# A change to a kernel

A Trainium2 kernel in raw Bass. Each change is traced through the code before it is run; then its result is given, and at the end why.

## The inputs

From the reference program:

~~~python
D_MODEL = 1024
BATCH = 1
SEQ = 256
DEPTH = 2
CHUNK = 64
N_A_LAYERS = max(1, DEPTH // 2)
N_B_LAYERS = DEPTH - N_A_LAYERS
N_HEADS = 16
HEAD_DIM = D_MODEL // N_HEADS
Q_BLOCK = 128
CONV_K = 31
N_EXPERTS = 16
N_GROUPS = 4
EXPERTS_PER_GROUP = N_EXPERTS // N_GROUPS
TOP_K = 2
D_EXPERT = D_MODEL
MOE_BLOCK = 256
ALPHA = (2.0 * DEPTH) ** 0.25
BETA = (8.0 * DEPTH) ** -0.25
LN_EPS = 1e-5
kernel_name = "yoco_conformer_fox_grouped_moe_deepnorm"
_drawn_inputs = setup_inputs
def setup_inputs(seed: int = 0) -> dict:
    key = jax.random.key(seed)
    ks = jax.random.split(key, 32)
    D, H, F, E = D_MODEL, N_HEADS, D_EXPERT, N_EXPERTS
    f32 = jnp.float32
    def nrm(i, shape, scale):
        return jax.random.normal(ks[i], shape, f32) * scale
    w_kvf = jnp.concatenate([
        nrm(20, (D, D), D ** -0.5),
        nrm(21, (D, D), BETA * D ** -0.5),
        nrm(22, (D, H), 0.1 * D ** -0.5)], axis=1)
    return {
        "x": nrm(0, (BATCH, SEQ, D), 1.0),
        "c": nrm(1, (BATCH, D), 1.0),
        "w_ada": nrm(2, (DEPTH, D, 6 * D), 0.1 * D ** -0.5),
        "b_ada": nrm(3, (DEPTH, 6 * D), 0.01),
        "ln_mix_g": 1.0 + nrm(4, (DEPTH, D), 0.02),
        "ln_mix_b": nrm(5, (DEPTH, D), 0.02),
        "ln_ffn_g": 1.0 + nrm(6, (DEPTH, D), 0.02),
        "ln_ffn_b": nrm(7, (DEPTH, D), 0.02),
        "w_pw1": nrm(8, (N_A_LAYERS, D, 2 * D), D ** -0.5),
        "b_pw1": nrm(9, (N_A_LAYERS, 2 * D), 0.01),
        "w_dw": nrm(10, (N_A_LAYERS, CONV_K, 1, D), CONV_K ** -0.5),
        "b_dw": nrm(11, (N_A_LAYERS, D), 0.01),
        "conv_ln_g": 1.0 + nrm(12, (N_A_LAYERS, D), 0.02),
        "conv_ln_b": nrm(13, (N_A_LAYERS, D), 0.02),
        "w_pw2": nrm(14, (N_A_LAYERS, D, D), BETA * D ** -0.5),
        "b_pw2": nrm(15, (N_A_LAYERS, D), 0.01),
        "w_ada_kv": nrm(16, (D, 2 * D), 0.1 * D ** -0.5),
        "b_ada_kv": nrm(17, (2 * D,), 0.01),
        "w_kvf": w_kvf,
        "b_f": 1.0 + 4.0 * jax.random.uniform(ks[23], (H,), f32),
        "w_q": nrm(24, (N_B_LAYERS, D, D), D ** -0.5),
        "w_o": nrm(25, (N_B_LAYERS, D, D), BETA * D ** -0.5),
        "router_w": nrm(26, (D, E), D ** -0.5),
        "router_b": nrm(27, (E,), 0.01),
        "w_gate": nrm(28, (DEPTH, E, D, F), D ** -0.5),
        "w_up": nrm(29, (DEPTH, E, D, F), D ** -0.5),
        "w_down": nrm(30, (DEPTH, E, F, D), BETA * F ** -0.5),
    }
def setup_inputs(seed=0):
    import zlib
    import numpy as np
    out = dict(_drawn_inputs(seed))
    spreads = {}
    factors = {'b_pw1': 3.617, 'conv_ln_g': 3.615, 'b_ada_kv': 4.046}
    for name, (base, spread) in spreads.items():
        noise = np.random.default_rng([zlib.crc32(name.encode()), seed]).standard_normal(out[name].shape)
        drawn = base * np.exp(spread * noise) if base else spread * noise
        out[name] = __import__('jax').numpy.asarray(drawn.astype(out[name].dtype))
    for name, factor in factors.items():
        out[name] = (out[name] * factor).astype(out[name].dtype)
    return out
~~~

## The kernel

This version passes the check below. Parts that the changes do not touch are left out, as marked.

~~~python
import collections
import math
from contextlib import ExitStack
import concourse.bass as bass
from concourse import mybir
F32 = mybir.dt.float32
I32 = mybir.dt.int32
ALU = mybir.AluOpType
ACT = mybir.ActivationFunctionType
AX = mybir.AxisListType
P = 128
BANK = 512
# ... lines 13 to 17 left out
def trunk_kernel(nc, x, c, w_ada, b_ada, ln_mix_g, ln_mix_b, ln_ffn_g, ln_ffn_b,
# ... lines 19 to 21 left out
    DEPTH, E, D, F = w_gate.shape
    SEQ = x.shape[1]
    TAPS = w_dw.shape[1]
    HEADS = b_f.shape[0]
    HD = D // HEADS
    GROUPS, PER = 4, 4
    TT = SEQ // P
    KD = D // P
    KH = KD // 2
# ... lines 31 to 33 left out
    assert (D, F, TT, HD, E, DEPTH) == (1024, 1024, 2, 64, GROUPS * PER, 2)
    QUART = D // STRIPS
    NC = QUART // P
# ... lines 37 to 42 stand in the diff
    SHIFTED = SEQ + 4 * (FOURS - 1)
    ADA_G = 4
    L_ADA0_G0 = 0
    L_PW1 = L_ADA0_G0 + ADA_G
    L_ADA0_G1 = L_PW1 + 4
    L_PW2 = L_ADA0_G1 + ADA_G
    L_ADA0_G2 = L_PW2 + 2
    L_ADAKV = L_ADA0_G2 + ADA_G
    L_MOE0 = L_ADAKV + ADA_G
    L_ADA1_G1 = L_MOE0 + 6 * E
    L_WK = L_ADA1_G1 + ADA_G
    L_WV = L_WK + 2
    L_ADA1_G0 = L_WV + 2
    L_WQ = L_ADA1_G0 + ADA_G
    L_WO = L_WQ + 2
    L_ADA1_G2 = L_WO + 2
    L_MOE1 = L_ADA1_G2 + ADA_G
# ... lines 60 to 62 left out
    BY_VECTOR = range(L_ADA1_G0, L_ADA1_G0 + ADA_G)
    home, earlier, due, opens = [], [], [], {}
# ... lines 65 to 76 left out
        earlier.append(None if i in opens else last_in.get(s))
# ... lines 78 to 104 left out
    with ctx:
        def sb(name, shape, dt=F32):
            return ctx.enter_context(nc.sbuf_tensor(name, shape, dt))
        def sem(name):
            return ctx.enter_context(nc.semaphore(name))
# ... lines 110 to 112 left out
        xs = sb("xs", [P, TT, D])
        hs = sb("hs", [P, TT, D])
        work = sb("work", [P, 7168 + KD * SEQ])
        hT = work[:, 7168:7168 + KD * SEQ].rearrange("p (k t) -> p k t", k=KD)
        rows = sb("rows", [P, BANK])
        colv = sb("colv", [P, KD, NROWS])
        cact = sb("cact", [P, KD])
# ... lines 120 to 123 left out
        ident = sb("ident", [P, P])
        before = sb("before", [P, P])
# ... lines 126 to 128 left out
        lncol = sb("lncol", [P, 8, KD])
        rescol = sb("rescol", [P, 4, KD])
        row_or_one = sb("row_or_one", [P, P])
        warm = sb("warm", [P, 1])
# ... lines 133 to 140 left out
        negm = sb("negm", [P, TT])
        stats = sb("stats", [P, TT, STRIPS, 6])
        mv = sb("mv", [P, TT, 2])
        rstd = sb("rstd", [P, TT])
# ... lines 145 to 206 left out
        rT = xs[:, :, :].rearrange("p t d -> p (t d)").rearrange("p (k t) -> p k t", k=KD)
# ... lines 208 to 214 left out
        PS = ctx.enter_context(nc.psum_tensor("PS", [P, 8, BANK], F32))
        B_GATE, B_UP, B_Y, B_M = 4, 5, 6, 7
# ... lines 217 to 234 left out
        rT_ready = sem("rT_ready")
# ... lines 236 to 255 left out
        n_half = sem("n_half")
        XT_begun = sem("XT_begun")
        x_kept = sem("x_kept")
        ada_done = sem("ada_done")
        ada_added = sem("ada_added")
        spread = sem("spread")
# ... lines 262 to 268 stand in the diff
        conv_summed = sem("conv_summed")
        conv_stacked = sem("conv_stacked")
        mean_done = sem("mean_done")
# ... lines 272 to 356 left out
        def by_chunk(a):
            return a.rearrange("s (h p k) -> s h k p", h=2, k=KH)
        def sums_chunks(t, h):
            tile = PS[:, 2 * h:2 * h + 2, QUART * t:QUART * (t + 1)]
            return tile.rearrange("s b (p k) -> s b p k", k=KH)
        def hs_chunks(t, h):
            tile = hs[:, t, h * HALF:(h + 1) * HALF]
            return tile.rearrange("s (k b p) -> s b p k", b=2, k=KH)
        def chunks(tile, t):
            return tile[:, t, :].rearrange("s (h k p) -> s h k p", h=2, k=KH)
        def stacks(i):
            tile = hflat[:, i * D:(i + 1) * D] if i < 2 else colrows
            return tile.rearrange("p (g m c) -> p g m c", g=4, c=32)
# ... lines 370 to 376 stand in the diff
        block = ctx.enter_context(nc.Block())
        @block.sync
        def _(sp):
            def load(index, source):
                if index in opens:
                    sp.wait_ge(logits_parted, 2 * opens[index] + 2)
                elif earlier[index] is not None:
# ... lines 384 to 407 left out
            sp.dma_start(cact[:, :], c.rearrange("o (p k) -> (o p) k", p=P)).then_inc(c_in, 16)
# ... lines 409 to 424 left out
        def _(pool):
            pool.memset(rows[:, :], 0.0).then_inc(rows_zeroed, 1)
            pool.wait_ge(rows_zeroed, 1)
            pool.memset(rows[ONE_ROW:ONE_ROW + 1, :], 1.0).then_inc(rows_zeroed, 1)
            pool.wait_ge(rows_zeroed, 2)
            pool.memset(ident[:, :], 0.0).then_inc(consts, 1)
# ... lines 431 to 458 left out
            pool.tensor_copy(row_or_one[:, :], ident[:, :]).then_inc(consts, 1)
# ... lines 460 to 462 left out
            for s in range(4):
                pool.tensor_copy(lane[32 * s:32 * s + 32, :], ident[32 * s:32 * s + 32, 32 * s:32 * s + 32]).then_inc(consts, 1)
# ... lines 465 to 467 left out
            pool.wait_ge(h_turned, 4)
# ... lines 469 to 483 left out
            def affine(to, gain, offset, scale, shift):
                pool.tensor_tensor(acol[:, to, 0, :], lncol[:, gain, :], mcol[:, scale[0], scale[1], :], ALU.mult).then_inc(acol_part, 1)
                pool.tensor_tensor(acol[:, to, 1, :], lncol[:, offset, :], mcol[:, scale[0], scale[1], :], ALU.mult).then_inc(acol_part, 1)
# ... lines 487 to 506 left out
            affine(OF_KV, FFN_G, FFN_B, (ROW_KV, 1), (ROW_KV, 0))
# ... lines 508 to 513 left out
        def _(act):
            def load_rows(row, src):
                act.dma_start(rows[row:row + src.shape[0], :], src).then_inc(rows_in, 16)
            for t in range(TT):
                act.dma_start(xs[:, t, :], x[0, t * P:(t + 1) * P, :]).then_inc(x_in, 16)
            act.wait_ge(c_in, 16)
            act.activation(cact[:, :], cact[:, :], ACT.Silu).then_inc(c_acted, 1)
            act.wait_ge(rows_zeroed, 2)
            for l in range(DEPTH):
# ... lines 523 to 529 stand in the diff
            for r in range(4):
                act.dma_start(brow[32 * r:32 * r + 1, :], b_pw2).then_inc(brow_in, 16)
            act.wait_ge(c_acted, 1)
            act.activation(warm[:, :], cact[:, 0:1], ACT.Sigmoid)
            turned = [0]
            def copy_hT(scale, shift, ready=None):
                if ready is not None:
                    act.wait_ge(acol_ready, ready)
                for b in (0, 2):
                    act.wait_ge(h_turned, 4 * turned[0] + b + 1)
# ... lines 540 to 546 stand in the diff
                cols[0] += 1
                act.wait_ge(col_done, cols[0])
                n = end - first
                act.activation(mcol[:, first:end, :, :].rearrange("p r v k -> p (r v k)").rearrange("p (r q j) -> p j q r", q=4, j=4),
                               PS[:, bank, 0:16 * n].rearrange("p (j q r) -> p j q r", j=4, q=4), ACT.Copy).then_inc(col_copied, 1)
            def keep_g2(l):
                act.wait_ge(g2_spread, l + 1)
                act.activation(g2b, PS[:, (7, 6)[l], BANK - QUART:BANK], ACT.Copy).then_inc(g2_kept, 1)
            norms = [0]
            def layer_norm_root(*columns_of):
                l, of_moe = divmod(norms[0] // TT, 2)
                if not of_moe:
                    act.wait_ge(y_ready, l + 1)
                    for t in range(TT):
                        act.activation(hs[:, t, :], PS[:, 2 * t:2 * t + 2, :].rearrange("p b n -> p (b n)"),
                                       ACT.Copy).then_inc(y_read, 1)
                for t in range(TT):
                    act.wait_ge(ln_var, norms[0] + 1)
                    act.activation(rstd[:, t:t + 1], mv[:, t, 1:2], ACT.Sqrt, bias=eps[:, 0:1]).then_inc(ln_sd, 1)
                    norms[0] += 1
                if norms[0] < 2 * TT * DEPTH:
# ... lines 568 to 591 stand in the diff
                def hidden_of(n, j):
                    act.wait_ge(gate_done, n)
                    act.activation(hh, gate_ps, ACT.Silu).then_inc(sil_ready, 1)
                    take_x(n + 1)
                    act.wait_ge(hh_turned, n)
                    act.activation(hhT_all[:, bass.ds(j * QUART, QUART)], hhT_ps, ACT.Copy).then_inc(hhT_kept, 1)
                def result_of(n, j):
                    act.wait_ge(hhT_kept, n + 1)
                    act.wait_ge(yb_copied, n)
                    act.activation(hhT.rearrange("p c s -> p (c s)"), hhT_all[:, bass.ds(j * QUART, QUART)],
                                   ACT.Copy).then_inc(hhT_copied, 1)
                act.wait_ge(routed, l + 1)
                take_x(act.snap(n_act) + 1)
                for e in range(E):
                    blocks = act.value_load(blocks_i[0:1, e:e + 1], min_val=1, max_val=MOST)
                    if e == 1 and l == 0:
                        copy_cols(B_UP, ROW_KV, ROW_KV + 1)
# ... lines 609 to 619 left out
            act.activation(colv[:, :, :], PS[:, 6, 0:KD * 40].rearrange("p (k r) -> p k r", r=40)[:, :, 0:NROWS],
                           ACT.Copy).then_inc(cols_copied, 1)
# ... lines 622 to 624 left out
            def copy_taps():
                act.wait_ge(taps_spread, 1)
                spread4 = PS[:, 7, 0:4 * 64].rearrange("p (g k m) -> p g k m", g=4, k=KD)
                act.activation(taps4[:, :, :, 0:FOURS - 1], spread4[:, :, :, 0:FOURS - 1], ACT.Copy).then_inc(taps_copied, 1)
                act.activation(taps4[0:96, :, :, FOURS - 1:FOURS], spread4[0:96, :, :, FOURS - 1:FOURS],
                               ACT.Copy).then_inc(taps_copied, 1)
            act.wait_ge(cols_copied, 1)
            for f in range(KD):
# ... lines 633 to 635 left out
                act.activation(SG[:, f % 2, :], PS[:, f % 4, SEQ:2 * SEQ], ACT.Sigmoid,
                               bias=colv[:, f, ROW_BB:ROW_BB + 1]).then_inc(sig_ready, 1)
                if f == 1:
# ... lines 639 to 647 stand in the diff
                if n >= SHIFTS:
                    act.wait_ge(shift_used, n - SHIFTS + 1)
                act.activation(shifted(n), PS[:, 5 + n % 3, 0:SHIFTED], ACT.Copy).then_inc(shift_copied, 1)
            def take_conv(i):
                f = CONV_PE[i]
                act.wait_ge(shift_used, 4 * (i + 1))
                act.activation(CV[:, f, :], PS[:, f % 4, 0:SEQ], ACT.Identity,
                               bias=colv[:, f, ROW_BDW:ROW_BDW + 1]).then_inc(conv_stacked, 1)
# ... lines 656 to 665 left out
            act.activation(crstd, PS[:, 6, 0:SEQ], ACT.Sqrt, scale=1.0 / D, bias=eps[:, 0:1]).then_inc(csd_ready, 1)
            for k in range(KD):
                act.wait_ge(cnorm_ready, k + 1)
                act.activation(hT[:, k, :], CV[:, k, :], ACT.Silu, bias=colv[:, k, ROW_LNB:ROW_LNB + 1],
                               scale=colv[:, k, ROW_LNG:ROW_LNG + 1]).then_inc(z_ready, 1)
# ... lines 671 to 675 left out
            for b in range(4):
                act.wait_ge(k_done, 1)
                act.activation(KT[:, 2 * b:2 * b + 2, :], PS[:, b, :].rearrange("p (k t) -> p k t", k=2),
                               ACT.Copy).then_inc(k_copied, 1)
            copy_cols(1, 4, 5)
            for kk in range(2):
                act.wait_ge(f_parted, kk + 1)
                act.activation(fparts[:, kk, :], PS[:, 2 + kk, 0:SEQ], ACT.Copy).then_inc(f_kept, 1)
            copy_hT(acol[:, OF_Q, 0, :], acol[:, OF_Q, 1, :], 3)
            act.wait_ge(fz_ready, 1)
            act.activation(fe, fe, ACT.Exp, scale=-1.0).then_inc(fe_ready, 1)
            act.wait_ge(fe_ready, 1)
            act.activation(fe, fe, ACT.Ln, bias=ones[:, 0:1]).then_inc(fln_ready, 1)
            def take_q(i):
                act.wait_ge(q_done, i + 1)
                act.activation(QT[:, i, :], PS[:, (i + 1) % 2, SEQ:2 * SEQ], ACT.Copy,
                               scale=float(HD) ** -0.5).then_inc(q_copied, 1)
            def probs(i):
# ... lines 694 to 696 left out
                for r in range(2):
                    for t in range(TT):
                        bank = 4 + 2 * (i % 2) + r
# ... lines 700 to 703 left out
            def take_pT(i):
# ... lines 705 to 707 left out
                act.activation(PRT[1], PS[:, 3, 0:3 * P], ACT.Copy).then_inc(pT_copied, 1)
            def take_o(i):
                act.wait_ge(o_done, i + 1)
                act.activation(QT[:, i, :], PS[:, i % 2, 0:SEQ], ACT.Copy).then_inc(o_copied, 1)
# ... lines 712 to 727 left out
            for t in range(TT):
                act.wait_ge(x_done, t + 1)
                act.dma_start(out[0, t * P:(t + 1) * P, :], xs[:, t, :]).then_inc(out_done, 16)
            act.wait_ge(out_done, 16 * TT)
        @block.tensor
        def _(pe):
# ... lines 734 to 743 left out
            def bias_rows(index, bank):
                pe.wait_ge(rows_in, ROWS)
                pe.wait_ge(ada_added, adas[0])
# ... lines 747 to 755 left out
            def ada_load(index, j, bank):
                if j == 2:
                    bias_rows(index, bank)
                arrived(index + j)
                for kk in range(2):
                    k = 2 * j + kk
                    for q in range(4):
                        last = pe.matmul(PS[32 * q:32 * q + 32, bank, :], cact[:, k:k + 1].to_broadcast([P, 32]),
                                         quarter(index + j, kk, 2)[:, q * BANK:(q + 1) * BANK],
                                         start=(k == 0), stop=(k == KD - 1), tile_position=(0, 32 * q),
                                         skip_group_check=True)
                        if kk == q == 0:
                            behind(last)
                if j < ADA_G - 1:
                    last.then_inc(half_free, 1)
                else:
                    last.then_inc(ada_done, 1)
                    owed[0] = 1
# ... lines 774 to 777 left out
            def spread_row(row, bank):
                n = spreads[0]
                if n >= 2:
                    pe.wait_ge(spread_used, n - 1)
                for i in range(2):
                    strip = slice(row(i) // 32 * 32, row(i) // 32 * 32 + 32)
                    last = pe.matmul(PS[:, bank + i, :], ident[strip, row(i):row(i) + 1].to_broadcast([32, P]), rows[strip, :],
                                     start=True, stop=True, tile_position=(strip.start, 0), skip_group_check=True)
                    if i == 0:
                        behind(last)
                last.then_inc(spread, 1)
                spreads[0] += 1
            def spread_g2(l):
                for q in range(STRIPS):
                    s, first, row = 2 + q // 2, QUART * (q % 2), 32 * (2 + q // 2) + 3 * l + 3
                    last = pe.matmul(PS[32 * q:32 * q + 32, (7, 6)[l], BANK - QUART:BANK],
                                     ident[32 * s:32 * s + 32, row:row + 1].to_broadcast([32, 32]),
                                     rows[32 * s:32 * s + 32, first:first + QUART], start=True, stop=True,
                                     tile_position=(32 * s, 32 * q), skip_group_check=True)
                last.then_inc(g2_spread, 1)
            def columns(bank, first, end):
                n = end - first
                for j in range(4):
                    last = pe.matmul(PS[:, bank, 4 * n * j:4 * n * (j + 1)].rearrange("p (q r) -> p q r", q=4), rows[:, j:BANK:4],
                                     ident[:, :].rearrange("p (q r) -> p q r", q=4)[:, :, first:end],
                                     start=True, stop=True, skip_group_check=True)
                    if j == 0:
                        behind(last)
                last.then_inc(col_done, 1)
# ... lines 807 to 829 stand in the diff
                        between()
                    arrived(index + h)
                    for kk in range(KH):
                        k = KH * h + kk
                        if chunk_ready is not None:
                            pe.wait_ge(chunk_ready, k + 1)
                        for t in range(TT):
                            for q in range(2):
                                last = pe.matmul(PS[:, banks + 2 * t + q, :], moving[:, k, t * P:(t + 1) * P],
                                                 quarter(index + h, kk, KH)[:, q * BANK:(q + 1) * BANK],
                                                 start=(k == 0 and not begun), stop=(k == KD - 1), skip_group_check=True)
# ... lines 841 to 844 left out
                last.then_inc(done, 1)
                owed[0] = 1
            def project_T(index, banks, done, between=()):
                for h in range(2):
                    arrived(index + h)
                    for kk in range(KH):
                        k = KH * h + kk
                        for f in range(KD):
                            last = pe.matmul(PS[:, banks + f // 2, (f % 2) * SEQ:(f % 2 + 1) * SEQ],
                                             quarter(index + h, kk, KH)[:, f * P:(f + 1) * P], hT[:, k, :],
                                             start=(k == 0 and f % 2 == 0), stop=(k == KD - 1),
                                             skip_group_check=True)
                            if k == f == 0:
                                behind(last)
                    if h == 0:
                        last.then_inc(half_free, 1)
                        for rows in between:
                            rows()
                last.then_inc(done, 1)
# ... lines 864 to 870 stand in the diff
                                         rw[:, 2 * q:2 * q + 2, :].rearrange("p k e -> p (k e)"), hT[:, 2 * q + kk, :],
                                         start=True, stop=True, tile_position=(0, 32 * q), skip_group_check=True)
# ... lines 873 to 881 left out
                def residual():
                    pe.wait_ge(rT_ready, l + 1)
                    for t in range(TT):
                        for k in range(KD):
                            for half in range(2):
                                of = slice(64 * half, 64 * half + 64)
                                bank, at = 2 * (k // KH) + half, QUART * t + k % KH
                                pe.matmul(PS[:, bank, at:at + QUART - 3:KH], rT[of, k, t * P:(t + 1) * P], ident[of, of],
# ... lines 890 to 899 stand in the diff
                pe.matmul(PS[:, B_UP, E:2 * E], before[:, :], r_sel[:, 1, :], start=False, stop=True)
# ... lines 901 to 908 stand in the diff
                        for q in range(STRIPS):
                            last = pe.matmul(X_ps[SLOTS * q:SLOTS * (q + 1), :], G[:, t, :],
                                             hs[:, t, q * QUART:(q + 1) * QUART], start=(t == 0),
                                             stop=(t == TT - 1), tile_position=(0, SLOTS * q),
                                             skip_group_check=True)
# ... lines 914 to 916 left out
                def turn_x(n):
                    pe.wait_ge(X_copied, n + l)
                    for cc in range(NC):
                        last = pe.transpose(XT_ps[:, cc * P:(cc + 1) * P], Xg[:, cc * P:(cc + 1) * P], ident[:, :])
                    last.then_inc(X_turned, 1)
                def strips(load, h, rows, dst, signal):
                    arrived(load + h)
                    for kk in range(KH):
                        q, cc = divmod(KH * h + kk, NC)
                        for s in range(STRIPS):
                            last = pe.matmul(dst[SLOTS * s:SLOTS * (s + 1), :], rows[:, cc, SLOTS * q:SLOTS * (q + 1)],
                                             quarter(load + h, kk, KH)[:, QUART * s:QUART * (s + 1)],
                                             start=(h == 0 and kk == 0), stop=(h == 1 and kk == KH - 1),
# ... lines 930 to 943 left out
                def combine(n, closes=False):
                    pe.wait_ge(yb_copied, n)
                    pe.wait_ge(GWT_copied, n)
                    for t in range(TT):
                        for s in range(STRIPS):
                            last = pe.matmul(sums(t, s),
# ... lines 950 to 952 left out
                                      skip_group_check=True)
# ... lines 954 to 973 left out
                    strips(load + 4, 1, hhT, y_ps, down_done)
                pe.wait_ge(routed, l + 1)
# ... lines 976 to 983 stand in the diff
                        columns(B_UP, ROW_KV, ROW_KV + 1)
                        pe.wait_ge(col_copied, 3)
# ... lines 986 to 991 stand in the diff
                combine(pe.snap(m_pe) + 1, closes=True)
            n_pe = ctx.enter_context(pe.register("blocks_pe"))
# ... lines 994 to 997 left out
            ada_load(L_ADA0_G0, 0, 4)
            pe.wait_ge(consts, CONSTS)
            pe.wait_ge(x_in, 16 * TT)
            turn_h(lambda t, k: by_chunk(xs[:, t, :])[:, k // KH, k % KH, :])
            for j in range(1, ADA_G):
                if j == ADA_G - 1:
                    pe.wait_ge(colrows_in, COLROWS)
                    for k in range(KD):
                        last = pe.transpose(PS[:, 6, k * 40:k * 40 + NROWS], colrows[0:NROWS, k * P:(k + 1) * P],
                                            ident[0:NROWS, 0:NROWS])
                    last.then_inc(cols_turned, 1)
# ... lines 1009 to 1015 stand in the diff
                    for q in range(4):
                        for s in range(4):
                            of_shift = colv[:, :, s:TAPS:4]
                            last = pe.matmul(PS[32 * s:32 * s + 32, 7, 64 * q:64 * (q + 1)].rearrange("p (k m) -> p k m", k=KD)[:, :, 0:of_shift.shape[2]],
                                             ident[:, 32 * q:32 * q + 32], of_shift, start=True, stop=True,
                                             tile_position=(0, 32 * s), skip_group_check=True)
# ... lines 1022 to 1029 stand in the diff
                if f >= 4:
                    pe.wait_ge(u_ready, f - 3)
                if f % 2 == 0:
                    arrived(L_PW1 + f // 2)
# ... lines 1034 to 1039 stand in the diff
                        if g == k == 0:
                            behind(last)
                last.then_inc(u_mm, 1)
# ... lines 1043 to 1045 left out
            def shift_u(i):
                f = CONV_PE[i]
                pe.wait_ge(u_ready, f + 1)
                for q in range(4):
# ... lines 1050 to 1052 left out
                    for s in range(4):
                        last = pe.matmul(PS[32 * s:32 * s + 32, 5 + n % 3, 0:SHIFTED], ident[:, 32 * q:32 * q + 32],
                                         U[:, f, s:s + SHIFTED], start=True, stop=True, tile_position=(0, 32 * s),
                                         skip_group_check=True)
# ... lines 1057 to 1087 left out
            for t in range(TT):
                for q in range(2):
                    r = 32 * (2 * t + q)
                    pe.matmul(PS[:, 2 * t + q, :], ones[r:r + 1, :], brow[r:r + 1, q * BANK:(q + 1) * BANK],
                              start=True, stop=False, skip_group_check=True)
# ... lines 1093 to 1097 left out
            for j in range(2, ADA_G):
                ada_load(L_ADA0_G1, j, 4)
            project(L_PW2, 0, y_ready, chunk_ready=z_ready, begun=True)
            pe.wait_ge(ada_added, 2)
            spread_mod(0, 2, 4)
            ada(L_ADA0_G2, 6)
            pe.wait_ge(ada_added, 3)
            spread_g2(0)
            columns(7, 2, 4)
            turn_n(1)
            moe(L_MOE0, 0)
            for j in range(ADA_G - 1):
# ... lines 1110 to 1116 stand in the diff
                spread_ln(3, 0, 4)
            def sum_acc():
                pe.wait_ge(k_copied, 4)
                pe.wait_ge(acc_ready, 2)
                bias_rows(L_ADA1_G0, 0)
                for q in range(4):
                    last = pe.matmul(PS[32 * q:32 * q + 32, 0, :], ones[:, 0:32], acc[:, q * BANK:(q + 1) * BANK],
                                     start=False, stop=True, tile_position=(0, 32 * q), skip_group_check=True)
# ... lines 1125 to 1128 left out
            pe.wait_ge(ada_added, 6)
            columns(1, 4, 5)
            for kk in range(2):
                for q in range(4):
                    last = pe.matmul(PS[32 * q:32 * q + 32, 2 + kk, 0:SEQ], wf[:, 2 * q:2 * q + 2, :].rearrange("p k e -> p (k e)"),
                                     hT[:, 2 * q + kk, :], start=True, stop=True, tile_position=(0, 32 * q),
                                     skip_group_check=True)
# ... lines 1136 to 1140 left out
            pe.wait_ge(v_copied, 4)
            for t in range(TT):
                for kk in range(2):
# ... lines 1144 to 1156 stand in the diff
                    if i == PAIRS - 1 and k == KH - 1:
                        last.then_inc(half_free, 1)
                last.then_inc(q_done, 1)
# ... lines 1160 to 1163 left out
            for r in (0, HD):
                pe.matmul(PS[r:r + HEADS, 3, 0:P], ltok[:, 0, :], upto[:, :], start=True, stop=True,
                          tile_position=(0, r), skip_group_check=True)
                pe.matmul(PS[r:r + HEADS, 3, P:2 * P], ltok[:, 0, :], ones[:, :], start=True, stop=False,
                          tile_position=(0, r), skip_group_check=True)
                last = pe.matmul(PS[r:r + HEADS, 3, P:2 * P], ltok[:, 1, :], upto[:, :], start=False, stop=True,
                                 tile_position=(0, r), skip_group_check=True)
# ... lines 1171 to 1174 left out
            def scores(i):
# ... lines 1176 to 1178 left out
                for t in range(TT):
# ... lines 1180 to 1184 left out
                    for r in range(2):
                        h = slice(HD * r, HD * r + HD)
                        one = HD * r + 2 * i + r
                        last = pe.matmul(PS[:, 4 + 2 * (i % 2) + r, o:o + n], ident[h, one:one + 1].to_broadcast([HD, P]),
                                         nfc[h, 0:n], start=False, stop=True, tile_position=(HD * r, 0),
                                         skip_group_check=True)
# ... lines 1191 to 1228 left out
            pe.wait_ge(ada_added, 7)
# ... lines 1230 to 1236 left out
        def _(dve):
# ... lines 1238 to 1242 left out
            turned, adas, spreads, norms, ys = [0], [0], [0], [0], [0]
            def copy_hT(scale, shift, ready=None):
                if ready is not None:
                    dve.wait_ge(acol_ready, ready)
                for b in (1, 3):
                    dve.wait_ge(h_turned, 4 * turned[0] + b + 1)
# ... lines 1249 to 1255 stand in the diff
                dve.wait_ge(ada_done, adas[0])
                if adas[0] > 1:
                    dve.wait_ge(ada_added, adas[0] - 1)
                dve.scalar_tensor_tensor(out=rows[:, :], in0=PS[:, bank, :], scalar=lane[:, row:row + 1],
                                         in1=rows[:, :], op0=ALU.mult, op1=ALU.add).then_inc(ada_added, 1)
# ... lines 1261 to 1264 left out
            def with_row(bank, dst, src, op, done=None):
                row = spread_banks(bank)
                for t in range(TT):
                    last = dve.tensor_tensor(dst(t), src(t), row if done is not None else by_chunk(row), op)
                    if done is not None:
                        last.then_inc(done, 1)
                if done is None:
                    last.then_inc(spread_used, 1)
                    dve.wait_ge(spread_used, spreads[0])
            def keep_x(banks):
                x_of = lambda t: by_chunk(xs[:, t, :])
                with_row(banks[0], x_of, lambda t: chunks(hs, t), ALU.mult)
                with_row(banks[1], x_of, x_of, ALU.add)
            def close_sublayer(ada_next=None, done=None):
# ... lines 1279 to 1286 left out
                else:
                    row = spread_banks(4)
                    for t in range(TT):
                        dve.wait_ge(y_read, TT * l + t + 1)
                        last = dve.tensor_tensor(hs[:, t, :], hs[:, t, :], row, ALU.mult)
                    last.then_inc(spread_used, 1)
                    dve.wait_ge(spread_used, spreads[0])
                    for t in range(TT):
                        last = dve.scalar_tensor_tensor(out=xs[:, t, :], in0=xs[:, t, :], scalar=ALPHA, in1=hs[:, t, :],
                                                        op0=ALU.mult, op1=ALU.add)
                    link(last)
                    for t in range(TT):
                        for q in range(2):
                            last = dve.bn_stats(stats[:, t, q, :], xs[:, t, q * BANK:(q + 1) * BANK])
                link(last)
                for t in range(TT):
                    dve.bn_aggr(mv[:, t, :], stats[:, t, 0:parts_of, :].rearrange("p q s -> p (q s)")).then_inc(ln_var, 1)
                norms[0] += 2
                if ada_next is not None:
                    add_ada(*ada_next)
                dve.wait_ge(ln_sd, norms[0])
                link(dve.reciprocal(rstd[:, :], rstd[:, :]))
                if done is None:
                    dve.scalar_tensor_tensor(out=negm[:, :], in0=mv[:, :, 0], scalar=-1.0, in1=rstd[:, :],
# ... lines 1311 to 1324 stand in the diff
                                             PS[:, 0:STRIPS, QUART * t:QUART * (t + 1)], mv[:, t, 0:1], rstd[:, t:t + 1],
                                             ALU.subtract, ALU.mult)
                link(last)
                row = spread_banks(6)
                for t in range(TT):
                    last = dve.tensor_tensor(xs[:, t, :], xs[:, t, :], row, ALU.mult)
                last.then_inc(spread_used, 1)
                dve.wait_ge(spread_used, spreads[0])
                with_row(4, lambda t: xs[:, t, :], lambda t: xs[:, t, :], ALU.add, done)
            def ranks(rank, values, rows):
                n = values.shape[-1]
                mine = values.unsqueeze(3).to_broadcast([P, rows, n, n])
                others = values.unsqueeze(2).to_broadcast([P, rows, n, n])
                dve.tensor_tensor(r_gt[:, 0:rows], others, mine, ALU.is_gt)
                link(dve.tensor_tensor(r_ge[:, 0:rows], others, mine, ALU.is_ge))
                link(dve.tensor_tensor(r_ge[:, 0:rows], r_ge[:, 0:rows],
                                       lower[:, :, :].unsqueeze(1).to_broadcast([P, rows, n, n]), ALU.mult))
                link(dve.tensor_tensor(r_ge[:, 0:rows], r_ge[:, 0:rows], r_gt[:, 0:rows], ALU.max))
                link(dve.tensor_reduce(rank, r_ge[:, 0:rows], AX.X, ALU.add))
            def moe(l):
# ... lines 1345 to 1351 left out
                dve.tensor_tensor(r_ex[:, :, :], r_p[:, :, :], r_s[:, :].unsqueeze(2).to_broadcast([P, TT, E]),
                                  ALU.subtract).then_inc(lmax_ready, 1)
# ... lines 1354 to 1397 left out
                dve.tensor_tensor(place[1][:, :], place[1][:, :], place[0][:, :], ALU.subtract).then_inc(counted, 1)
# ... lines 1399 to 1436 left out
                def result_of(n):
                    for i in range(2):
                        last = dve.tensor_scalar(late[i][:, :], late[i][:, :], float(SLOTS), None, ALU.subtract)
# ... lines 1440 to 1454 left out
                dve.tensor_tensor(r_wn[:, :, :], r_wn[:, :, :], r_hit[:, :, :], ALU.subtract).then_inc(weighed, 1)
                dve.wait_ge(weighed, WEIGHED * l + 4)
                dve.tensor_reduce(share[1][:, :], r_wn[:, :, :], AX.X, ALU.add).then_inc(weighed, 1)
                for i in range(2):
                    dve.tensor_copy(late[i][:, :], place[i][:, :]).then_inc(weighed, 1)
# ... lines 1460 to 1466 stand in the diff
                    with dve.Fori(0, blocks):
                        hidden_of(dve.snap(n_dve) + 1)
# ... lines 1469 to 1480 left out
            dve.wait_ge(rows_in, ROWS)
            add_ada(1, 4)
# ... lines 1483 to 1578 left out
            for t in range(TT):
                for q in range(2):
                    dve.wait_ge(v_done, 1)
                    dve.tensor_copy(V[:, t, q * BANK:(q + 1) * BANK], PS[:, 4 + 2 * t + q, :]).then_inc(v_copied, 1)
# ... lines 1583 to 1590 left out
            dve.scalar_tensor_tensor(out=ltok, in0=fz, scalar=0.0, in1=fe, op0=ALU.min,
                                     op1=ALU.subtract).then_inc(logf_ready, 1)
# ... lines 1593 to 1648 left out
~~~

## The check

Each version is built for the chip and then run in the instruction-level simulator with its race detector on. The run must end, and the outputs must be finite and agree with the reference within bounds. A version can fail by a data race, a semaphore race, a deadlock, NaN or inf, wrong values, a read of memory that it has not written, or a refusal by the build. The simulator fills memory that was never written with NaN and refuses most reads of bytes that still belong to an earlier tile.

## Change 1, to the kernel above

~~~diff
--- before.py
+++ after.py
@@ -37,6 +37,7 @@
     assert HALF == BANK and SLOTS * STRIPS == P
     ROW_KV, MOD_ROWS = 7, 8
     BIAS_ROW, BIAS_KV, NORM_ROW, ONE_ROW = 8, 40, 72, 96
+    NORM_ROWS = (NORM_ROW, NORM_ROW + 32)
     ROW_BA, ROW_BB, ROW_BDW, ROW_LNG, ROW_LNB = range(TAPS, TAPS + 5)
     NROWS = TAPS + 5
     FOURS = (TAPS + 3) // 4
@@ -262,7 +263,9 @@
         spread_used = sem("spread_used")
         h_ready = sem("h_ready")
         h_turned = sem("h_turned")
-        hT_copied = sem("hT_copied")
+        hT_by_act = sem("hT_by_act")
+        hT_by_dve = sem("hT_by_dve")
+        rT_begun = sem("rT_begun")
         u_mm = sem("u_mm")
         sig_ready = sem("sig_ready")
         u_ready = sem("u_ready")
@@ -370,7 +373,7 @@
         CONSTS = 25
         COLROWS = 16 * 6
         ROUTER = 16 * 6
-        ROWS = 16 * 7
+        ROWS = 16 * 11
         MIX_G, MIX_B, FFN_G, FFN_B = 0, 2, 4, 6
         OF_FFN0, OF_KV, OF_Q, OF_FFN1 = range(4)
         COUNTED, WEIGHED = 4, 7
@@ -523,7 +526,8 @@
                 load_rows(BIAS_ROW + 12 * l, b_ada[l].rearrange("(r n) -> r n", n=BANK))
             load_rows(BIAS_KV, b_ada_kv.rearrange("(r n) -> r n", n=BANK))
             for n, w in enumerate((ln_mix_g, ln_mix_b, ln_ffn_g, ln_ffn_b)):
-                load_rows(NORM_ROW + 4 * n, w.rearrange("l (h n) -> (l h) n", n=BANK))
+                for h in range(2):
+                    load_rows(NORM_ROWS[h] + 2 * n, w[:, h * BANK:(h + 1) * BANK])
             for r, w in ((0, w_dw[0, 0:16, 0, :]), (16, w_dw[0, 16:TAPS, 0, :]), (ROW_BA, b_pw1.rearrange("o (r d) -> (o r) d", r=2)), (ROW_BDW, b_dw),
                          (ROW_LNG, conv_ln_g), (ROW_LNB, conv_ln_b)):
                 act.dma_start(colrows[r:r + w.shape[0], :], w).then_inc(colrows_in, 16)
@@ -540,7 +544,7 @@
                     for k in (2 * b, 2 * b + 1):
                         last = act.activation(hT[:, k, :], PS[:, b, (k % 2) * SEQ:(k % 2 + 1) * SEQ], ACT.Identity,
                                               bias=shift[:, k:k + 1], scale=scale[:, k:k + 1])
-                    last.then_inc(hT_copied, 1)
+                    last.then_inc(hT_by_act, 1)
                 turned[0] += 1
             cols = [0]
             def copy_cols(bank, first, end):
@@ -568,24 +572,28 @@
                     act.wait_ge(shift_ready, norms[0] // TT)
                     if of_moe:
                         for t in range(TT):
-                            last = act.activation(hs_chunks(t, 1), sums_chunks(t, 1), ACT.Identity, bias=negm[:, t:t + 1],
-                                                  scale=rstd[:, t:t + 1])
-                        last.then_inc(n_half, 1)
+                            act.activation(hs_chunks(t, 1), sums_chunks(t, 1), ACT.Identity, bias=negm[:, t:t + 1],
+                                           scale=rstd[:, t:t + 1]).then_inc(n_half, 1)
                         return
-                    act.activation(chunks(hs, 1)[:, 1], by_chunk(xs[:, 1, :])[:, 1], ACT.Identity, bias=negm[:, 1:2],
-                                   scale=rstd[:, 1:2]).then_inc(n_half, 1)
+                    for t in range(TT):
+                        act.activation(chunks(hs, t)[:, 1], by_chunk(xs[:, t, :])[:, 1], ACT.Identity, bias=negm[:, t:t + 1],
+                                       scale=rstd[:, t:t + 1]).then_inc(n_half, 1)
                     copy_cols(*columns_of)
                     if l == 0:
                         keep_g2(0)
             def moe(l):
+                def residual_T(chunks_of, done):
+                    for k in chunks_of:
+                        last = act.activation(rT[:, k, :], PS[:, k // 2, (k % 2) * SEQ:(k % 2 + 1) * SEQ], ACT.Identity,
+                                              bias=rescol[:, 2 + l, k:k + 1], scale=rescol[:, l, k:k + 1])
+                    last.then_inc(done, 1)
+                residual_T(range(2), rT_begun)
                 act.wait_ge(logits_parted, 2 * l + 1)
                 act.activation(parts[:, 0, :], PS[:, B_GATE, 0:SEQ], ACT.Copy).then_inc(parts_kept, 1)
                 act.wait_ge(lmax_ready, l + 1)
                 act.activation(r_ex[:, :, :], r_ex[:, :, :], ACT.Exp).then_inc(lexp_ready, 1)
-                for k in range(KD):
-                    last = act.activation(rT[:, k, :], PS[:, k // 2, (k % 2) * SEQ:(k % 2 + 1) * SEQ], ACT.Identity,
-                                          bias=rescol[:, 2 + l, k:k + 1], scale=rescol[:, l, k:k + 1])
-                last.then_inc(rT_ready, 1)
+                residual_T(range(2, KD), rT_ready)
+                act.activation(warm[:, :], cact[:, 0:1], ACT.Silu)
                 def take_x(n):
                     act.wait_ge(X_summed, n + l)
                     act.activation(Xg, X_ps, ACT.Copy).then_inc(X_copied, 1)
@@ -639,9 +647,9 @@
                     copy_taps()
                 if f == 4:
                     act.wait_ge(lncol_done, 1)
-                    norm_cols = PS[:, 5, 0:64].rearrange("p (j v h) -> p j v h", j=4, h=2)
-                    act.activation(lncol[:, :, :].rearrange("p v (h j) -> p j v h", h=2), norm_cols, ACT.Copy)
-                    act.activation(rescol[:, :, :].rearrange("p v (h j) -> p j v h", h=2), norm_cols[:, :, 0:4, :], ACT.Copy,
+                    norm_cols = PS[:, 5, 0:64].rearrange("p (j h v) -> p j h v", j=4, h=2)
+                    act.activation(lncol[:, :, :].rearrange("p v (h j) -> p j h v", h=2), norm_cols, ACT.Copy)
+                    act.activation(rescol[:, :, :].rearrange("p v (h j) -> p j h v", h=2), norm_cols[:, :, :, 0:4], ACT.Copy,
                                    scale=ALPHA).then_inc(lncol_in, 1)
             def take_shifted(n):
                 act.wait_ge(u_shifted, n + 1)
@@ -807,23 +815,27 @@
             def spread_mod(l, v, bank):
                 spread_row(lambda i: 32 * (2 * (v % 2) + i) + 1 + 3 * l + v // 2, bank)
             def spread_ln(n, l, bank):
-                spread_row(lambda i: NORM_ROW + 4 * n + 2 * l + i, bank)
+                spread_row(lambda i: NORM_ROWS[i] + 2 * n + l, bank)
             hs_turned = [0]
-            def turn_h(chunk):
-                n = hs_turned[0]
-                for b in range(4):
-                    for k in (2 * b, 2 * b + 1):
-                        for t in range(TT):
-                            last = pe.transpose(PS[:, b, (k % 2) * SEQ + t * P:(k % 2) * SEQ + (t + 1) * P],
-                                                chunk(t, k), ident[:, :])
-                    last.then_inc(h_turned, 1)
+            def turn_h(chunk, norms=None):
+                for t in range(TT):
+                    if norms is not None:
+                        pe.wait_ge(h_ready, TT * (norms - 1) + t + 1)
+                        pe.wait_ge(n_half, TT * (norms - 1) + t + 1)
+                    for k in range(KD):
+                        last = pe.transpose(PS[:, k // 2, (k % 2) * SEQ + t * P:(k % 2) * SEQ + (t + 1) * P],
+                                            chunk(t, k), ident[:, :])
+                        if t == TT - 1 and k % 2 == 1:
+                            last.then_inc(h_turned, 1)
                 hs_turned[0] += 1
             def turn_n(norms):
-                pe.wait_ge(h_ready, norms)
-                pe.wait_ge(n_half, norms)
-                turn_h(lambda t, k: hs[:, t, k * P:(k + 1) * P])
-            def h_there():
-                pe.wait_ge(hT_copied, 4 * hs_turned[0])
+                turn_h(lambda t, k: hs[:, t, k * P:(k + 1) * P], norms)
+            def h_there(k):
+                by = (hT_by_act, hT_by_dve)[k // 2 % 2]
+                pe.wait_ge(by, 2 * hs_turned[0] - 1 + k // KH)
+            def all_h_there():
+                h_there(KD - 3)
+                h_there(KD - 1)
             def project(index, banks, done, chunk_ready=None, moving=hT, between=None, begun=False):
                 for h in range(2):
                     if h == 1 and between is not None:
@@ -864,7 +876,7 @@
                 owed[0] = 1
             def moe(index, l):
                 pe.wait_ge(router_in, ROUTER)
-                h_there()
+                all_h_there()
                 for kk in range(2):
                     for q in range(4):
                         last = pe.matmul(PS[32 * q:32 * q + 32, (B_GATE, B_M)[kk], 0:SEQ],
@@ -890,10 +902,9 @@
                                           start=(t == 0 and k % KH == 0), stop=True, tile_position=(64 * half, 0),
                                           skip_group_check=True)
                 if l == 0:
-                    for j in range(ADA_G - 1):
-                        ada_load(L_ADAKV, j, B_GATE)
-                else:
-                    residual()
+                    pe.wait_ge(rT_begun, 1)
+                    for j in range(2):
+                        ada_load(L_ADAKV, j, 0)
                 pe.wait_ge(sel_ready, l + 1)
                 pe.matmul(PS[:, B_UP, 0:E], before[:, :], r_sel[:, 0, :], start=True, stop=True)
                 pe.matmul(PS[:, B_UP, E:2 * E], ones[:, :], r_sel[:, 0, :], start=True, stop=False)
@@ -901,8 +912,8 @@
                 pe.matmul(PS[:, B_M, 0:E], ones[:, :], r_sel[:, 0, :], start=True, stop=False)
                 pe.matmul(PS[:, B_M, 0:E], ones[:, :], r_sel[:, 1, :], start=False, stop=True).then_inc(pos_done, 1)
                 if l == 0:
-                    ada_load(L_ADAKV, ADA_G - 1, B_GATE)
-                    residual()
+                    for j in range(2, ADA_G):
+                        ada_load(L_ADAKV, j, 0)
                 def sum_x(n):
                     pe.wait_ge(G_built, n + l)
                     for t in range(TT):
@@ -976,8 +987,6 @@
                 pe.wait_ge(g2_kept, l + 1)
                 sum_x(pe.snap(n_pe) + 1)
                 turn_x(pe.snap(n_pe) + 1)
-                if l == 0:
-                    pe.wait_ge(ada_added, 4)
                 for e in range(E):
                     blocks = pe.value_load(blocks_i[0:1, e:e + 1], min_val=1, max_val=MOST)
                     if e == 1 and l == 0:
@@ -986,6 +995,10 @@
                     with pe.Fori(0, blocks):
                         hidden_of(pe.snap(n_pe) + 1, index + 6 * e)
                         pe.reg_add(n_pe, n_pe, 1)
+                    if e == 0:
+                        if l == 0:
+                            pe.wait_ge(ada_added, 4)
+                        residual()
                     with pe.Fori(0, blocks):
                         result_of(pe.snap(m_pe) + 1, index + 6 * e)
                         pe.reg_add(m_pe, m_pe, 1)
@@ -1009,7 +1022,6 @@
                 ada_load(L_ADA0_G0, j, 4)
             pe.wait_ge(ada_added, 1)
             columns(5, 1, 2)
-            h_there()
             for f in range(KD):
                 if f == 2:
                     pe.wait_ge(cols_copied, 1)
@@ -1022,8 +1034,9 @@
                     last.then_inc(taps_spread, 1)
                 if f == 3:
                     for j in range(4):
-                        last = pe.matmul(PS[:, 5, 16 * j:16 * (j + 1)], rows[:, j:BANK:4], ident[:, NORM_ROW:NORM_ROW + 16],
-                                         start=True, stop=True, skip_group_check=True)
+                        of_norms = ident[:, :].rearrange("p (q r) -> p q r", q=4)[:, 2:4, NORM_ROW % 32:NORM_ROW % 32 + 8]
+                        last = pe.matmul(PS[:, 5, 16 * j:16 * (j + 1)].rearrange("p (h v) -> p h v", h=2), rows[:, j:BANK:4],
+                                         of_norms, start=True, stop=True, skip_group_check=True)
                         if j == 0:
                             behind(last)
                     last.then_inc(lncol_done, 1)
@@ -1034,6 +1047,8 @@
                 tile = slot(L_PW1 + f // 2).rearrange("p (k v f) -> p k v f", k=KD, v=2)
                 for g in range(2):
                     for k in range(KD):
+                        if f == g == 0 and k % 2 == 0:
+                            h_there(k)
                         last = pe.matmul(PS[:, f % 4, g * SEQ:(g + 1) * SEQ],
                                          tile[:, k, g, (f % 2) * P:(f % 2 + 1) * P],
                                          hT[:, k, :], start=(k == 0), stop=(k == KD - 1), skip_group_check=True)
@@ -1110,7 +1125,7 @@
                 ada_load(L_ADA1_G1, j, 6)
             turn_n(2)
             ada_load(L_ADA1_G1, ADA_G - 1, 6)
-            h_there()
+            all_h_there()
             def ffn_rows():
                 pe.wait_ge(ada_added, 5)
                 spread_ln(2, 0, 6)
@@ -1144,13 +1159,14 @@
                     last = pe.matmul(PS[:, 7, t * HEADS:(t + 1) * HEADS], fparts[:, kk, t * P:(t + 1) * P],
                                      lane[:, kk * HEADS:(kk + 1) * HEADS], start=(kk == 0), stop=(kk == 1))
             last.then_inc(f_done, 1)
-            h_there()
             def query(i):
                 if i >= 5:
                     pe.wait_ge(o_copied, i - 4)
                 for k in range(KD):
                     if i == 0 and k % KH == 0:
                         arrived(L_WQ + k // KH)
+                    if i == 0 and k % 2 == 0:
+                        h_there(k)
                     last = pe.matmul(PS[:, (i + 1) % 2, SEQ:2 * SEQ],
                                      quarter(L_WQ + k // KH, k % KH, KH)[:, i * P:(i + 1) * P], hT[:, k, :],
                                      start=(k == 0), stop=(k == KD - 1), skip_group_check=True)
@@ -1249,7 +1265,7 @@
                     for k in (2 * b, 2 * b + 1):
                         last = dve.tensor_scalar(hT[:, k, :], PS[:, b, (k % 2) * SEQ:(k % 2 + 1) * SEQ],
                                                  scale[:, k:k + 1], shift[:, k:k + 1], ALU.mult, ALU.add)
-                    last.then_inc(hT_copied, 1)
+                    last.then_inc(hT_by_dve, 1)
                 turned[0] += 1
             def add_ada(row, bank):
                 adas[0] += 1
@@ -1311,14 +1327,12 @@
                                              op0=ALU.mult, op1=ALU.mult).then_inc(shift_ready, 1)
                     if of_moe:
                         for t in range(TT):
-                            last = dve.tensor_scalar(hs_chunks(t, 0), sums_chunks(t, 0), mv[:, t, 0:1], rstd[:, t:t + 1],
-                                                     ALU.subtract, ALU.mult)
-                        last.then_inc(h_ready, 1)
+                            dve.tensor_scalar(hs_chunks(t, 0), sums_chunks(t, 0), mv[:, t, 0:1], rstd[:, t:t + 1],
+                                              ALU.subtract, ALU.mult).then_inc(h_ready, 1)
                         return
-                    dve.tensor_scalar(chunks(hs, 1)[:, 0], by_chunk(xs[:, 1, :])[:, 0], mv[:, 1, 0:1], rstd[:, 1:2],
-                                      ALU.subtract, ALU.mult)
-                    dve.tensor_scalar(chunks(hs, 0), by_chunk(xs[:, 0, :]), mv[:, 0, 0:1], rstd[:, 0:1],
-                                      ALU.subtract, ALU.mult).then_inc(h_ready, 1)
+                    for t in range(TT):
+                        dve.tensor_scalar(chunks(hs, t)[:, 0], by_chunk(xs[:, t, :])[:, 0], mv[:, t, 0:1], rstd[:, t:t + 1],
+                                          ALU.subtract, ALU.mult).then_inc(h_ready, 1)
                     return
                 for t in range(TT):
                     last = dve.tensor_scalar(xs[:, t, :].rearrange("p (b n) -> p b n", b=STRIPS),
@@ -1460,7 +1474,7 @@
                 dve.wait_ge(weighed, WEIGHED * (l + 1))
                 take_xT(dve.snap(n_dve) + 1)
                 if l == 0:
-                    add_ada(ROW_KV, B_GATE)
+                    add_ada(ROW_KV, 0)
                 build_GW(dve.snap(m_dve) + 1)
                 for e in range(E):
                     blocks = dve.value_load(blocks_i[0:1, e:e + 1], min_val=1, max_val=MOST)
~~~

### Trace

1. Hunks in order.
 - `NORM_ROWS = (72, 104)` is added.
 - `hT_copied` becomes `hT_by_act` and `hT_by_dve`; `rT_begun` is new.
 - `ROWS` goes from 112 to 176. The norm weights load as eight 2-row DMAs into `rows`.
 - ScalarE `copy_hT` increments `hT_by_act`; the VectorE one increments `hT_by_dve`.
 - `n_half` and `h_ready` now count per token tile, and the mixer norm is split by column half.
 - ScalarE `residual_T` is cut into chunks 0-1 (`rT_begun`) and 2-7 (`rT_ready`). A warm Silu is added.
 - `norm_cols` changes axis order, `spread_ln` changes rows, and the `lncol` matmul changes its selector.
 - `turn_h` runs t outermost. `h_there(k)` and `all_h_there()` replace the single wait.
 - ADAKV moves from bank 4 to bank 0, and `residual()` moves behind the hidden loop of expert 0.
 - Fine waits replace `h_there()` before the first pointwise matmul and before `query`.

2. Do the norm rows fit? `b_ada` fills 8..31, KV bias 40..43, modulation rows 32s+1..7, and `ONE_ROW` is 96. The new rows are 72..79 and 104..111, which are disjoint from all of these. The loads number 2 + 1 + 8 = 11, and 16*11 = 176 equals `ROWS`. Each source `w[:, h*BANK:(h+1)*BANK]` is [2,512].

3. Does `lncol` keep its meaning? The selector `[:, 2:4, 8:16]` takes ident columns 72..79 and 104..111, so output (h, v) is row 72+32h+v with v = 2n+l. The old row order was 4n+2l+h, that is v = 2n+l with h inside. The copy pairs `p (j h v)` with `p v (h j) -> p j h v`, both [P,4,2,8]. `[:, :, :, 0:4]` is MIX_G and MIX_B for both layers, as `rescol[:, l]` and `rescol[:, 2 + l]` expect. In `spread_ln` the strips start at 64 and 96 and write banks `bank` and `bank+1`, so two row tiles never share a bank.

4. Are the per-tile counts right? Each norm adds two to `h_ready` and two to `n_half`. For norms=1 PE waits 1 then 2; for norms=2, 3 then 4. The last norm returns no h and no `turn_n` needs it. On ScalarE, `norms[0] < 8` excludes it too. The new ScalarE write of `hs[:, 0]` half 1 follows `shift_ready`, which VectorE posts after its linked reads of hs, so that overwrite is ordered.

5. Does `turn_h` signal complete banks? At t=1, k=1 the increment follows (t=0, k=0,1) and (t=1, k=0,1): bank 0 is full. MATMULs complete in program order, as the Trainium skill's TensorE page says, so the counts 4n+1..4n+4 still mean banks 0..3.

6. `h_there(k)` arithmetic for turn n: k=0 waits act ≥ 2n-1, k=2 waits dve ≥ 2n-1, k=4 act ≥ 2n, k=6 dve ≥ 2n. ScalarE posts after banks 0 and 2, VectorE after banks 1 and 3, so the data halves match. `all_h_there` uses k=5 (act, 2n) and k=7 (dve, 2n): complete.

7. Is `rT`, an alias of `xs`, written too early? ScalarE reaches `residual_T(range(2), rT_begun)` after its `copy_hT` waited `h_turned` up to 4n+3. Those transposes followed PE's wait on both `h_ready` counts, so VectorE's reads of xs are over. The first part reads bank 0, which VectorE never copies. The rest waits `lmax_ready`, downstream of `all_h_there`, so there is no collision on banks 1 and 3.

8. ADAKV in bank 0: PE has passed `all_h_there` and then `rT_begun` ≥ 1, so both readers of bank 0 are finished. Loads j=0,1 accumulate there, the selection matmuls go to banks 5 and 7, and j=2,3 follow. `add_ada(ROW_KV, 0)` reads after `ada_done`. `residual()`, which restarts banks 0-3, comes after `ada_added` ≥ 4. `columns(B_UP, ROW_KV, ...)` at e=1 comes after that same wait. B_GATE no longer holds ADAKV, so the dropped early wait guards nothing there.

9. Can the moved `residual()` hang, or follow a combine? Its suppliers, `rT_ready` and `add_ada`, stand before the expert loops on ScalarE and VectorE. The final `combine(pe.snap(m_pe) + 1)` is counted with `m_pe`, which advances only in the result loop, after `residual()`. The bodies of `hidden_of` and `result_of` on PE are partly left out, but no printed combine precedes the start flags.

10. The warm Silu reads `cact` and writes `warm` [P,1]. In `moe(0)` the earlier write of `warm` is on the same engine, with a ScalarE wait on `cols_copied` between them.

11. First pointwise matmul, f=0: which bank does it overwrite while copies may still run? `PS[:, f % 4, ...]` is bank 0. `h_there(0)` means ScalarE has finished both halves of bank 0, so the start at k=0 hits only freed bytes. By k=6 all four banks are copied, before f=1 touches bank 1.

12. The same question for `query(0)`: the output is `PS[:, (i + 1) % 2, SEQ:2 * SEQ]`, so bank 1, columns 256..511. At k=0 the only copy wait is `h_there(0)`, which is `hT_by_act`, meaning bank 0. Bank 1 is read by VectorE: in `for b in (1, 3)`, k=2 reads columns 0..255 and k=3 reads columns 256..511, and only then does `hT_by_dve` rise. PE waits for that at k=2, after the k=0 and k=1 matmuls (k=0 with `start=True`) have written those columns.

13. Does another wait cover it? The removed `h_there()` waited for all four copies. What remains between is `pe.wait_ge(v_copied, 4)`, the f matmuls into bank 7, and `arrived(L_WQ)`. `v_copied` would help only if VectorE's Q-side `copy_hT` stood before its V copies. Its call is in left-out lines, so this is not certain. That copy needs `acol_ready` 3, which depends on the columns taken after `ada_added` 6, while V copies need only `v_done`. No printed wait before the k=0 matmul names `hT_by_dve`.

14. Consequence: the k=0 matmul can overwrite the transposed chunk 3 under VectorE's read, in the same bank and quadrants. The Trainium skill's PSUM page says a TensorE write against a VectorE read in one bank and quadrant is a collision, and that nothing arbitrates it. Even if the copy usually finished first, ScalarE's bank-0 count gives no order with VectorE's bank-1 read.

15. Ranking: row layout, counts, aliases and the bank-0 move close. The one open place is `query(0)` writing bank 1 behind a bank-0 wait. It should appear as an unordered PE write against a VectorE read in PSUM; damaged hT values would follow from it. The remaining doubt is the unseen position of VectorE's Q copy relative to `v_copied`. Forecast: a data race.

Verdict before the run: it fails with a data race (chance of passing: 20 in 100).

### Result

The version failed with a data race.

~~~text
PsumBankConflict: PSUM bank conflict (core 0): PE WRITE(PS) and the earlier DVE READ(PS) both use PSUM bank 0, partitions 0-31, and nothing orders them: the earlier instruction is DVE instruction #694 and engine PE is only synchronized with DVE instructions through #693.
Prior Instruction I-12386 : DVE TensorScalarPtr out=[dt.float32@hs_set+1024:[[2048, 128], [1, 128], [128, 4]]] in=[dt.float32@PS_set+256:[[4096, 128], [512, 2], [1, 256]], dt.float32@mv_set+2:[[4, 128], [1, 1]], dt.float32@rstd_set+1:[[2, 128], [1, 1]]] op0=AluOpType.subtract reverse0=False op1=AluOpType.mult reverse1=False apply_transpose=False is_tensor_scalar_addr=False is_scalar_tensor_tensor=False is_tensor_tensor_scan=False negate_second_output=False  update:S[h_ready]++1
Current Instruction I-7270 :  PE Matmult wait:S[n_half]>=3 out=[dt.float32@PS_set:[[4096, 128], [1, 128]]] in=[dt.float32@ident_set:[[128, 128], [1, 128]], dt.float32@hs_set:[[2048, 128], [1, 128]]] start_tensor_calc=True stop_tensor_calc=True is_transpose=True tile_size=(128, 128) tile_position=(0, 0) 
~~~

## Trying a fix

PE's transpose waits `n_half` >= 3 and reads `hs` at 0: t=0, k=0 of `turn_n(2)`, writing bank 0, columns 0..127. DVE #694 reads `PS` from +256, two banks by 256 columns: `sums_chunks(1, 0)`, columns 256..511 of banks 0 and 1. The count 3 that `turn_h` now takes at t=0 covers only #693, the t=0 norm. ScalarE's `sums_chunks(1, 1)` stands likewise in banks 2 and 3. Mixer norms read `xs`, so per-tile waits suit them. An even `norms` needs both counts at `TT * norms` before its first transpose; the wait in `turn_h` is the one place for both readers. The same slip: `query(0)` starts bank 1 behind bank 0's `h_there(0)`; it needs `h_there(2)` before k=0.

~~~diff
--- before.py
+++ after.py
@@ -821,6 +821,7 @@
                 for t in range(TT):
                     if norms is not None:
-                        pe.wait_ge(h_ready, TT * (norms - 1) + t + 1)
-                        pe.wait_ge(n_half, TT * (norms - 1) + t + 1)
+                        normed = TT * norms if norms % 2 == 0 else TT * (norms - 1) + t + 1
+                        pe.wait_ge(h_ready, normed)
+                        pe.wait_ge(n_half, normed)
                     for k in range(KD):
                         last = pe.transpose(PS[:, k // 2, (k % 2) * SEQ + t * P:(k % 2) * SEQ + (t + 1) * P],
@@ -1168,4 +1169,6 @@
                     if i == 0 and k % 2 == 0:
                         h_there(k)
+                        if k == 0:
+                            h_there(2)
                     last = pe.matmul(PS[:, (i + 1) % 2, SEQ:2 * SEQ],
                                      quarter(L_WQ + k // KH, k % KH, KH)[:, i * P:(i + 1) * P], hT[:, k, :],
~~~

With 4 on both counts before its first transpose, `turn_n(2)` cannot touch banks 0-3 under a norm's read; the mixer norms keep their per-tile order. Both norm loops post two counts without needing these transposes, so no wait is circular. In `query(0)` the wait already stood at k=2 and only moves earlier, so bank 1 is free at k=0. The risk left is a later fault in the moved `residual()` or ADAKV, whose neighbours are partly left out. A pass is likelier than not. Chance of passing: 74 in 100.

The patched version passed the check.

The pass confirms that waiting for 4 on both counts closes the reported pair; the patched version was not run on a chip. It cures the fault, giving up the start of tile 0's transposes during tile 1's MoE norm; mixer norms keep theirs. `h_there(2)` makes the matmuls of k=0 and k=1 in `query(0)` wait for bank 1's copy as well. No run tested that hunk alone, and whether its race was real rests on the left-out place of VectorE's Q copy.

## Why change 1 failed

The PSUM page of the Trainium skill decides: TensorE writing while VectorE reads one bank and quadrant collides without arbitration, at disjoint columns too. On a chip, where the two overlap, it raises an error and the read mostly gets wrong data. Not run on one.

Before the change, one increment after both tiles on each semaphore, and one wait for each, protected these lines.

The trace in hindsight. The race came by another cause than the trace's. Step 4 met the deciding place, "for norms=2, 3 then 4", but tested only the counts and the `hs` overwrite, not which PSUM banks the second tile's norm still reads. Step 15 is false where it lists "counts" among what closes, and at "The one open place is `query(0)`". Steps 12 to 14 point to a possible second race, which step 13 leaves to left-out lines. The patched version orders that pair with `h_there(2)` at `k == 0`; no run reported the pair, so the result does not settle whether it was a fault.

To carry over. When a wait is split per tile so that PE may start early, check that no other engine's work on the tiles not yet signalled still reads or writes a PSUM bank and 32-partition quadrant that PE will write, as well as that the input tile is ready.
